# A change to a kernel

A Trainium2 kernel in Tile. Each change is traced through the code before it is run; then its result is given, and at the end why.

## The inputs

From the reference program:

~~~python
D_MODEL = 1024
BATCH = 1
SEQ = 512
DEPTH = 2
N_MIXERS = 2
N_POOL_LAYERS = (DEPTH + 1) // 2
N_ATTN_LAYERS = DEPTH // 2
ALPHA = (2.0 * DEPTH) ** 0.25
BETA = (8.0 * DEPTH) ** -0.25
LN_EPS = 1e-5
POOL_WINDOWS = (2, 4, 8, 16)
N_GROUPS = len(POOL_WINDOWS)
GROUP_W = D_MODEL // N_GROUPS
HEAD_DIM = 64
N_HEADS = D_MODEL // (2 * HEAD_DIM)
V_DIM = 2 * HEAD_DIM
D_ATTN = N_HEADS * V_DIM
Q_BLOCK = 128
NUM_BUCKETS = 32
MAX_EXACT = NUM_BUCKETS // 2
MAX_DISTANCE = 128
D_FF = ((int(math.ceil(8 * D_MODEL / 3)) + 255) // 256) * 256
kernel_name = "hybrid_pool_diffattn_deepnorm"
_drawn_inputs = setup_inputs
def setup_inputs(seed: int = 0) -> dict:
    key = jax.random.key(seed)
    ks = jax.random.split(key, 20)
    f32 = jnp.float32
    nrm = lambda k, s: jax.random.normal(k, s, f32)
    x = nrm(ks[0], (BATCH, SEQ, D_MODEL))
    pool_w = nrm(ks[1], (N_POOL_LAYERS, N_GROUPS, GROUP_W, GROUP_W)) * (GROUP_W ** -0.5) * BETA
    pool_scale = 1.0 + 0.02 * nrm(ks[2], (N_POOL_LAYERS, D_MODEL))
    w_qk = nrm(ks[3], (N_ATTN_LAYERS, D_MODEL, 2 * D_ATTN)) * (D_MODEL ** -0.5)
    w_v = nrm(ks[4], (N_ATTN_LAYERS, D_MODEL, D_ATTN)) * (D_MODEL ** -0.5) * BETA
    w_qkv = jnp.concatenate([w_qk, w_v], axis=-1)
    w_o = nrm(ks[5], (N_ATTN_LAYERS, D_ATTN, D_MODEL)) * (D_ATTN ** -0.5) * BETA
    lam_p = 0.1 * nrm(ks[6], (N_ATTN_LAYERS, 4, HEAD_DIM))
    subln_g = 1.0 + 0.02 * nrm(ks[7], (N_ATTN_LAYERS, V_DIM))
    rel_table = 0.5 * nrm(ks[8], (NUM_BUCKETS, N_HEADS))
    w_gate = nrm(ks[9], (DEPTH, D_MODEL, D_FF)) * (D_MODEL ** -0.5) * BETA
    w_up = nrm(ks[10], (DEPTH, D_MODEL, D_FF)) * (D_MODEL ** -0.5) * BETA
    w_down = nrm(ks[11], (DEPTH, D_FF, D_MODEL)) * (D_FF ** -0.5) * BETA
    ln_mix_g = 1.0 + 0.02 * nrm(ks[12], (DEPTH, D_MODEL))
    ln_mix_b = 0.02 * nrm(ks[13], (DEPTH, D_MODEL))
    ln_ffn_g = 1.0 + 0.02 * nrm(ks[14], (DEPTH, D_MODEL))
    ln_ffn_b = 0.02 * nrm(ks[15], (DEPTH, D_MODEL))
    return {"x": x, "pool_w": pool_w, "pool_scale": pool_scale, "w_qkv": w_qkv, "w_o": w_o,
            "lam_p": lam_p, "subln_g": subln_g, "rel_table": rel_table, "w_gate": w_gate,
            "w_up": w_up, "w_down": w_down, "ln_mix_g": ln_mix_g, "ln_mix_b": ln_mix_b,
            "ln_ffn_g": ln_ffn_g, "ln_ffn_b": ln_ffn_b}
def setup_inputs(seed=0):
    import zlib
    import numpy as np
    out = dict(_drawn_inputs(seed))
    spreads = {}
    factors = {'pool_scale': 8.0, 'subln_g': 8.0}
    for name, (base, spread) in spreads.items():
        noise = np.random.default_rng([zlib.crc32(name.encode()), seed]).standard_normal(out[name].shape)
        drawn = base * np.exp(spread * noise) if base else spread * noise
        out[name] = __import__('jax').numpy.asarray(drawn.astype(out[name].dtype))
    for name, factor in factors.items():
        out[name] = (out[name] * factor).astype(out[name].dtype)
    return out
~~~

## The kernel

This version passes the check below. Parts that the changes do not touch are left out, as marked.

~~~python
import math
from contextlib import ExitStack
import numpy as np
import concourse.bass as bass
import concourse.tile as tile
from concourse import mybir
from concourse._compat import with_exitstack
from concourse.masks import make_identity
F32 = mybir.dt.float32
F32R = mybir.dt.float32r
BF16 = mybir.dt.bfloat16
AF = mybir.ActivationFunctionType
ALU = mybir.AluOpType
P = 128
S = 512
D = 1024
FF = 2816
DEPTH = 2
KB = D // P
SB = S // P
FB = FF // P
HEADS = 8
HD = 64
WINDOWS = (2, 4, 8, 16)
GW = D // 4
ALPHA = (2.0 * DEPTH) ** 0.25
EPS = 1e-5
LAMBDA_INIT = 0.8 - 0.6 * math.exp(-0.3 * 1)
NUM_BUCKETS = 32
MAX_EXACT = 16
MAX_DISTANCE = 128
MASKED = -1.0e30
LINE = 640
OFF = [0, 128, 384, 768]
AOFF = [896, 256, 640, 0]
AW = 1408
NSC = 1280
WARM = 6
WBUFS = 6
RAWS = 5
HALF = FB // 2
EXTRA = 8
OUTER = ("P1", "Q5", "P6", "Q3", "P2", "P7", "Q4")
DOWN = ("P1", "Q5", "P6", "Q3", "P7", "P2", "Q4")
SPLIT = tuple(tuple(range(k, HALF)) for k in (2, 0))
SPARE = 9
# ... lines 47 to 53 stand in the diff
    nc = tc.nc
    keep = ctx.enter_context(tc.tile_pool(name="keep", bufs=1))
    ps = ctx.enter_context(tc.tile_pool(name="ps", bufs=8, space=bass.MemoryType.PSUM))
    dram = ctx.enter_context(tc.tile_pool(name="dram", bufs=1, space=bass.MemoryType.DRAM))
    def bank(name):
        return ps.tile([P, 512], F32, tag="bank", name=name)
    xt = keep.tile([P, 2, 2, KB, 256], F32R, name="xt")
    def region(name):
        return keep.tile([P, 8192], F32R, tag="region", name=name)
    pooled = region("pooled").rearrange("p (i k t) -> p i k t", i=2, k=KB)
    ph, pl = pooled[:, 0], pooled[:, 1]
    def weight_pair(name):
        return tuple(
            keep.tile([P, 1024], F32R, tag=f"w{q}", name=f"{name}{q}", bufs=WBUFS) for q in "hl"
        )
    first_pair = weight_pair("pw0")
    res = keep.tile([P, SB, D], F32, name="res")
    def load_x(s):
        nc.sync.dma_start(out=res[:, s, :], in_=x[s * P : (s + 1) * P, :])
    parts = {}
    raws = {}
    fetched = [0]
    divided = [0]
    total = wall.shape[0] + EXTRA + SPARE
    shift = []
    sources = {}
    def fetch(upto):
        while fetched[0] < min(upto, total):
            c = fetched[0]
            raw = keep.tile([P, 1024], F32, tag="raw", name=f"raw{c}", bufs=RAWS)
# ... lines 84 to 86 left out
            elif c in sources:
# ... lines 88 to 94 left out
    def split(dst_h, dst_l, src, scale=1.0, low=None):
        if scale != 1.0:
            nc.scalar.mul(dst_h, src, scale)
            nc.vector.scalar_tensor_tensor(
                dst_l, src, scale, dst_h.bitcast(F32), op0=ALU.mult, op1=ALU.subtract
            )
        else:
            nc.scalar.copy(dst_h, src)
            (low or nc.vector).tensor_tensor(dst_l, src, dst_h.bitcast(F32), op=ALU.subtract)
    def cast(upto):
        for c in range(divided[0], min(upto, total)):
            if c not in parts:
# ... lines 107 to 109 left out
                nc.scalar.copy(parts[c][0], raw)
    def ready(upto, low=None):
        while divided[0] < min(upto, total):
# ... lines 113 to 115 left out
            (low or nc.vector).tensor_tensor(l, raws.pop(c), h.bitcast(F32), op=ALU.subtract)
# ... lines 117 to 122 left out
        nc.tensor.matmul(acc, ah, bh, start=start, stop=False)
        nc.tensor.matmul(acc, ah, bl, start=False, stop=False)
        nc.tensor.matmul(acc, al, bh, start=False, stop=stop)
# ... lines 126 to 138 left out
    def load_gb(n, queue=nc.sync):
        gb = keep.tile([P, 2, D], F32, tag="gb", name=f"gb{n}")
        queue.dma_start(out=gb[:, 0, :], in_=lng[n : n + 1, :].broadcast_to([P, D]))
        queue.dma_start(out=gb[:, 1, :], in_=lnb[n : n + 1, :].broadcast_to([P, D]))
        gbs[n] = gb
    def residual(s, d, acc, scale=ALPHA):
        z = res[:, s, d * 512 : (d + 1) * 512]
        nc.vector.scalar_tensor_tensor(z, z, scale, acc, op0=ALU.mult, op1=ALU.add)
    stats = {}
    def stat(n, s, d):
        if (n, s) not in stats:
            stats[n, s] = keep.tile([P, 2, 6], F32, tag="st", name=f"st{n}_{s}", bufs=4)
        nc.vector.bn_stats(stats[n, s][:, d, :], res[:, s, d * 512 : (d + 1) * 512])
    scales = {}
    def spread_of(n, s):
        mv = keep.tile([P, 2], F32, tag="mv", name=f"mv{n}_{s}", bufs=2)
        nc.vector.bn_aggr(mv, stats.pop((n, s)))
        rs = keep.tile([P, 1], F32, tag="rs", name=f"rs{n}_{s}", bufs=2)
# ... lines 157 to 159 left out
        else:
            nc.vector.tensor_scalar(rs, mv[:, 1:2], scalar1=EPS, scalar2=None, op0=ALU.add)
            nc.gpsimd.tensor_tensor(rs, rs, mhalf, op=ALU.pow)
        scales[n, s] = (mv, rs)
    def norm(n, s, done=None):
        if (n, s) not in scales:
            spread_of(n, s)
        mv, rs = scales.pop((n, s))
        z = res[:, s, :]
        if not done:
            nc.vector.tensor_scalar(
                z, z, scalar1=mv[:, 0:1], scalar2=rs, op0=ALU.subtract, op1=ALU.mult
# ... lines 172 to 175 left out
        for c in halves:
            nc.vector.scalar_tensor_tensor(
                z[:, c], z[:, c], mv[:, 0:1], gb[:, 0, c], op0=ALU.subtract, op1=ALU.mult
            )
        for c in halves:
            nc.vector.scalar_tensor_tensor(
                z[:, c], z[:, c], rs, gb[:, 1, c], op0=ALU.mult, op1=ALU.add
            )
            done(s, c)
    def affine(n, s):
        z = res[:, s, :]
        gb = gbs[n]
        nc.vector.tensor_tensor(z, z, gb[:, 0, :], op=ALU.mult)
        nc.vector.tensor_tensor(z, z, gb[:, 1, :], op=ALU.add)
    turns = {}
    def turns_of(n, s):
        turns[n, s] = [bank(f"pt{n}_{s}_{i}") for i in range(2)]
        for kk in range(KB):
            nc.tensor.transpose(
                turns[n, s][kk // 4][:, kk % 4 * P : (kk % 4 + 1) * P],
                res[:, s, kk * P : (kk + 1) * P],
# ... lines 197 to 203 left out
    def turned_half(n, s, i, pt, y=None):
# ... lines 205 to 207 left out
        elif not own:
            y = keep.tile([P, 4, P], F32, tag="y", name=f"y{n}_{s}_{i}", bufs=2)
        for k in range(4):
            kk = 4 * i + k
            src = pt[:, k * P : (k + 1) * P]
            g, b = (t[:, n, kk : kk + 1] for t in (gT, bT))
            if own:
                nc.vector.tensor_scalar(
                    y[:, k, :], src, scalar1=g, scalar2=b, op0=ALU.mult, op1=ALU.add
# ... lines 217 to 223 left out
    def turned(n, s):
        for i, pt in enumerate(turns.pop((n, s))):
# ... lines 226 to 231 left out
    gsum = dram.tile([3, 4, P, 1024], F32, name="gsum")
    second_wall = wall.shape[0] - 3 * FB
    def gate_blocks(k):
        return [wall[second_wall + 4 * k + i] for i in range(4)]
    def gate_piece(k, p):
        b = gate_blocks(k)
        made = {"Q5": 0, "P6": 1, "P7": 2, "Q4": 3}
        return gsum[k, made[p]] if p in made else b[{"P1": 0, "P2": 3, "Q3": 2}[p]]
    def add_in_dram(dst, src):
        for j in range(2):
            c = slice(j * 512, (j + 1) * 512)
            nc.gpsimd.dma_start(out=dst[:, c], in_=src[:, c], accum_op=ALU.add)
    def copy_in_dram(dst, src):
        nc.gpsimd.dma_start(out=dst, in_=src)
    def sums_of(b11, b12, b21, b22, t1, t3, t4, t2):
        for step in (
            ((copy_in_dram, t1, b11), (copy_in_dram, t3, b12)),
            ((add_in_dram, t1, b12), (add_in_dram, t3, b22)),
            ((copy_in_dram, t2, t1),),
            ((add_in_dram, t2, b22),),
            ((copy_in_dram, t4, t2),),
            ((add_in_dram, t4, b21),),
        ):
            for f, dst, src in step:
                f(dst, src)
            yield
    def sums_ahead():
        chains = []
        for k in range(3):
            g11, g12, g22, g21 = gate_blocks(k)
            chains.append(sums_of(g11, g12, g21, g22, *(gsum[k, m] for m in (0, 2, 3, 1))))
# ... lines 263 to 270 stand in the diff
        nc.scalar.preload_act_table_set("silu_and_others")
        scrow = pp.tile([1, D], F32, name="scrow")
        nc.scalar.dma_start(out=scrow, in_=pscale)
        d0 = pp.tile([16, 4, 16], F32, name="d0")
        nc.scalar.dma_start(out=d0, in_=first)
        for c in (slice(0, 512), slice(512, D)):
            nc.sync.dma_start(out=res[:, 1, c], in_=x[P : 2 * P, c])
        load_x(0)
        fetch(1)
        load_x(2)
        fetch(2)
        load_x(3)
        still = pp.tile([P, P], F32, name="still")
        nc.vector.memset(still, 0.0)
        pick = pp.tile([P, P], F32R, name="pick")
        nc.vector.memset(pick.bitcast(F32), 0.0)
        for r in (0, 32):
            nc.vector.memset(pick[r : r + 1].bitcast(F32), 1.0)
        after = pp.tile([P, 144], F32, name="after")
        nc.gpsimd.iota(
            after, pattern=[[1, 144]], base=0, channel_multiplier=-1,
            allow_small_or_imprecise_dtypes=True,
        )
        nc.gpsimd.affine_select(
            out=after, in_=after, pattern=[[1, 144]], compare_op=ALU.is_ge, fill=1024.0,
            base=0, channel_multiplier=-1,
        )
        make_identity(nc, ident)
        srows = pp.tile([P, D], F32R, name="srows")
        for c in range(2):
            nc.gpsimd.memset(srows[:, c * 512 : (c + 1) * 512].bitcast(F32), 0.0)
# ... lines 302 to 317 left out
        for g, w in enumerate(WINDOWS):
            nc.vector.tensor_scalar(
                band[:, g, 0:144], after, scalar1=float(w), scalar2=1.0 / w, op0=ALU.is_lt, op1=ALU.mult
            )
        own = ident.unsqueeze(1).to_broadcast([P, 4, P])
        def split_scale(c):
            cc = slice(c * 512, (c + 1) * 512)
            nc.scalar.copy(srows[0:1, cc], scrow[:, cc])
# ... lines 326 to 329 left out
        nc.scalar.copy(edge, band[:, :, :144])
        split_scale(0)
        split_scale(1)
        nc.scalar.copy(edge[:16, :, 0:16], d0)
        made = {(i, g): bank(f"pool{i}_{g}") for i in range(2) for g in range(4)}
# ... lines 335 to 344 left out
        def scale_weights(c):
            raw = raws[c]
            for j in range(2):
                r = raw[:, j * 512 : (j + 1) * 512].rearrange("p (k e) -> p k e", k=2)
                by = (scale if c else spreads[0])[:, j * GW : (j + 1) * GW]
                nc.vector.tensor_tensor(
                    r, r, by.unsqueeze(1).to_broadcast([P, 2, GW]), op=ALU.mult
                )
        def pool_weights(c, between=lambda: None):
            h, l = weight_pair(f"pw{c}") if c else first_pair
            raw = raws.pop(c)
            cols = [slice(j * 512, (j + 1) * 512) for j in range(2)]
            for cc in cols:
                nc.scalar.copy(h[:, cc], raw[:, cc])
# ... lines 359 to 361 left out
            pw.append((h, l))
# ... lines 363 to 385 left out
        def mixed(s, *ds):
            if s not in mixes:
                mixes[s] = [bank(f"mix{s}_{d}") for d in range(2)]
            acc = mixes[s]
            for g in [2 * d + i for d in ds for i in range(2)]:
                h, l = pw[g // 2]
                o = acc[g // 2][:, (g % 2) * GW : (g % 2 + 1) * GW]
                for k in range(2):
                    kk = 2 * g + k
                    c0 = (g % 2) * 512 + k * GW
                    mm3(
                        o,
                        (ph[:, kk, s * P : (s + 1) * P], pl[:, kk, s * P : (s + 1) * P]),
# ... lines 399 to 411 left out
        nc.scalar.copy(scale, spreads[1])
# ... lines 413 to 425 left out
        nc.scalar.copy(tbh, tb)
        nc.scalar.copy(ohr, oh_)
# ... lines 428 to 438 left out
        nc.scalar.copy(parts[3][0], raws[3])
# ... lines 440 to 454 left out
        nc.scalar.copy(gbT.rearrange("p a n k -> p (a n k)"), pt[:, : lrows.shape[0]])
# ... lines 456 to 460 left out
        pts = [turns.pop((0, i)) for i in range(2)]
        second = pp.tile([P, 4, P], F32, name="second")
        split_turned(0, 0, turned_half(0, 0, 0, pts[0][0]))
        nc.vector.tensor_tensor(
            parts[3][1], raws.pop(3), parts[3][0].bitcast(F32), op=ALU.subtract
# ... lines 466 to 468 left out
        y = turned_half(0, 1, 1, pts[1][1], second)
# ... lines 470 to 482 left out
        line = pp.tile([HEADS, LINE], F32, name="line")
        far = pp.tile([HEADS, 1], F32, name="far")
        nc.scalar.copy(far, b1[:HEADS, P - 1 : P])
# ... lines 486 to 490 left out
    coming = sums_ahead()
    base = [2]
    ROWS = [slice(k, k + n) for k, n in PAIRS]
    def ffn(layer, late):
# ... lines 495 to 498 left out
        early_sums = layer > 0
        c1 = c0 + 2 * FB + SPARE * layer
        w1 = c1 - (EXTRA + SPARE) * layer
        tt = nc.vector.tensor_tensor
        with tc.tile_pool(name=f"ffn{layer}", bufs=1) as fp:
            hid = fp.tile([P, FB, S], F32, name=f"hid{layer}")
# ... lines 505 to 516 left out
            def fetch_item(j):
                p, i = items[j]
                w = 512 * PAIRS[i][1]
                t = keep.tile([P, 1024], F32, tag="raw", name=f"r{layer}_{j}", bufs=RAWS)[:, :w]
                src = {"P1": 0, "P2": 2, "Q3": 3}
                if p in src:
                    nc.sync.dma_start(out=t, in_=block(i, src[p]))
                else:
                    m = {"Q5": 0, "P6": 3, "P7": 1, "Q4": 2}[p]
                    nc.sync.dma_start(out=t, in_=tsum[m, i, :, :w])
                drops[j] = t
            def refill():
                while held[0] < RAWS:
                    if fetched[0] < c1:
                        fetch(fetched[0] + 1)
                    elif fetched_items[0] < len(items):
# ... lines 533 to 537 left out
            chunks, index, place, steps = [], {}, {}, []
            def step(kind, j):
                if kind == "cast" and steps and steps[-1][0] == "low":
                    steps.insert(len(steps) - 1, (kind, j))
                else:
                    steps.append((kind, j))
            def straight(c):
                step("cast", len(chunks))
                step("low", len(chunks))
                chunks.append((c, ()))
            if early_sums:
                for j, w in enumerate(FIRST):
                    place[w] = j
                    straight(c0 + j)
            for k in range(3 if early_sums else 0, HALF):
                j0 = index[k] = len(chunks)
                c = c0 + 4 * k + (SPARE if early_sums else 0)
                if k in split_pairs:
# ... lines 556 to 563 left out
                    ).split(", "):
                        steps.append((w[:-2], j0 + int(w[-1])))
# ... lines 566 to 575 left out
            while steps and steps[0][1] in finished:
                steps.pop(0)
            steps = [w for w in steps if w[1] not in finished]
            def advance(upto, strict=False):
                upto = min(upto, len(chunks))
                while not all(j in finished for j in range(upto)):
                    kind, j = steps.pop(1 if strict and steps[0][1] >= upto else 0)
                    c, pair = chunks[j]
                    refill()
                    t = raws[c]
                    if kind == "sum":
                        tt(t, raws[pair[0]], raws[pair[1]], op=ALU.add)
                    elif kind == "cast":
                        halves[j] = weight_pair(f"g{layer}_{j}")
                        nc.scalar.copy(halves[j][0], t)
                    else:
                        h, l = halves[j]
                        tt(l, t, h.bitcast(F32), op=ALU.subtract)
                        finished.add(j)
                    for d in set((c,) + pair):
                        if uses[d] == (kind, j):
                            raws.pop(d)
                            held[0] -= 1
            def ahead(upto):
                advance(upto)
# ... lines 601 to 612 left out
            def gated(f, pg, pu):
                sg = keep.tile([P, S], F32, tag="y", name=f"sg{layer}_{f}", bufs=2)
                nc.scalar.activation(sg, pg, AF.Silu)
                tt(hid[:, f, :], sg, pu, op=ALU.mult)
            def quarter(a, i, b):
                return xt[:, a, i, 4 * b : 4 * b + 4, :]
            def spare(row):
                return hid[:, row : row + 2, :].rearrange("p r (a t) -> p (r a) t", a=2)
            def sums_of_x():
                def high(m, t):
                    nc.scalar.copy(xs[:, m, 0], t)
                def low(m, t):
                    tt(xs[:, m, 1], t, xs[:, m, 0].bitcast(F32), op=ALU.subtract)
                if early_sums:
                    r0, r1, r2, r3 = (saved[a, i] for a in (1, 0) for i in range(2))
                    saved.clear()
                else:
                    r0, r1, r2, r3 = spare(4), spare(15), spare(6), spare(17)
                    for a, b, t in ((0, 0, r2), (0, 1, r3), (1, 0, r0), (1, 1, r1)):
                        tt(t, quarter(a, 0, b).bitcast(F32), quarter(a, 1, b).bitcast(F32), op=ALU.add)
                        if b:
                            yield
                tt(r1, r0, r1, op=ALU.subtract)
                high(0, r1)
                if early_sums:
                    yield
                    low(0, r1)
                tt(r0, r2, r0, op=ALU.subtract)
                if not early_sums:
                    high(2, r0)
                    yield
                tt(r2, r1, r2, op=ALU.subtract)
                high(1, r2)
                if early_sums:
# ... lines 647 to 649 left out
                yield
                if early_sums:
                    low(1, r2)
                    yield
                tt(r3, r3, r2, op=ALU.add)
                high(3, r3)
                low(2, r0)
                yield
                if not early_sums:
                    low(1, r2)
                    yield
                low(3, r3)
                yield
            terms = {}
            rows_of = hid.rearrange("p (j k) t -> p j k t", j=2)
            def term_slice(k):
                return slice(k % 2 * 512, (k % 2 + 1) * 512)
            def load_terms(k):
# ... lines 668 to 674 left out
                else:
                    t = keep.tile([P, 2, 2, 512], F32, tag="gb", name=f"b{layer}_{k}")
                for j in range(2):
                    nc.gpsimd.dma_start(out=t[:, j], in_=src[:, j])
                nc.gpsimd.dma_start(out=t[:, 0], in_=src[:, :, 1], accum_op=ALU.add)
                terms[k] = t
            def add_terms(k):
# ... lines 682 to 688 left out
                else:
                    t = keep.tile([P, 2, 2, 512], F32, tag="gb", name=f"b{layer}_{k}")
# ... lines 691 to 693 left out
                yield
                q(out=t[:, 0], in_=src[:, :, 1], accum_op=ALU.add)
                q(out=t[:, 1, 0], in_=src[:, 0, 1], accum_op=ALU.add)
                yield
                q(out=t[:, 1, 0], in_=src[:, 1, 1], accum_op=ALU.add)
                yield
# ... lines 700 to 703 left out
                owed.append((dst[2], src[:, 1, 0]))
                yield
            owed = []
            def settle():
                for dst, src in owed:
                    nc.gpsimd.dma_start(out=dst, in_=src, accum_op=ALU.add)
                owed.clear()
            def all_terms():
                for k in range(2 * AHEAD, HALF, 2):
                    for i, _ in enumerate(zip(*(add_terms(k) for k in range(k, min(k + 2, HALF))))):
                        if i == 0:
                            settle()
                        yield
                settle()
            def sum_terms(k):
                t = terms.pop(k)
                tt(t[:, 1, 1], t[:, 0, 0], t[:, 1, 1], op=ALU.add)
                tt(t[:, 1, 0], t[:, 1, 1], t[:, 1, 0], op=ALU.add)
                yield
                dst = tsum[:, k // 2, :, term_slice(k)].rearrange("(j r) p t -> p j r t", j=2)
                for j in range(2):
                    nc.scalar.dma_start(out=dst[:, j], in_=t[:, j])
                if k + 2 < HALF - 1:
                    load_terms(k + 2)
                if k == HALF - 2:
                    load_terms(HALF - 1)
            summed_rows = [0]
            behind = []
            def weight_sums():
                g = sum_terms(summed_rows[0])
                summed_rows[0] += 1
                next(g)
                behind.append(g)
            def sum_hidden(k):
                first, second = hid[:, k, :256], hid[:, k, 256:]
                a12, a22 = hid[:, k + HALF, :256], hid[:, k + HALF, 256:]
                u = fp.tile([P, 2, 256], F32, tag="u", name=f"u{layer}_{k}", bufs=1)
                v = fp.tile([P, 2, 2, 256], F32R, tag="v", name=f"v{layer}_{k}", bufs=2)
                tt(u[:, 0, :], first, second, op=ALU.subtract)
                tt(second, second, a22, op=ALU.subtract)
                tt(u[:, 1, :], a12, first, op=ALU.subtract)
                tt(u[:, 1, :], u[:, 1, :], second, op=ALU.add)
                yield
                nc.scalar.copy(v[:, :, 0, :], u)
                yield
# ... lines 749 to 754 stand in the diff
                        behind.remove(g)
            def split_item(j):
                w = 512 * PAIRS[items[j][1]][1]
                if final and j >= 30 and j % 3 == 2:
                    free = xt[:, j // 3 % 2, j // 6 % 2].rearrange("p k t -> p (k t)")
                    h, l = (free[:, o : o + w] for o in (0, 1024))
                else:
                    h, l = (t[:, :w] for t in weight_pair(f"d{layer}_{j}"))
                split(h, l, drops.pop(j))
                made[j] = (h, l)
            def left(j):
                p, i = items[j]
                r, m = ROWS[i], PAIRS[i][1]
                o = 2 * (j % 2)
                t = xs[:, j // 2 % 4, :, o : o + m, :]
                if p in ("P7", "Q3"):
                    nc.gpsimd.dma_start(out=t.bitcast(F32), in_=ssum[:, 0 if p == "P7" else 1, :, r, :])
                else:
                    q = slice(r.start + HALF, r.stop + HALF)
                    src = {
                        "P1": hid[:, r, :256], "Q5": hid[:, r, 256:], "P6": hid[:, r, :256],
                        "P2": hid[:, q, :256], "Q4": hid[:, q, 256:],
                    }[p]
                    if p == "P6":
                        tt(src, hid[:, r, 256:], src, op=ALU.subtract)
                    split(t[:, 0], t[:, 1], src)
                made[j] += (t[:, 0], t[:, 1])
            def prepare(upto, lefts):
                while prepared[0] < min(upto, len(items)):
                    refill()
                    split_item(prepared[0])
                    held[0] -= 1
                    prepared[0] += 1
                while prepared[1] < min(lefts, len(items)):
                    left(prepared[1])
                    prepared[1] += 1
            def plain(f):
                k = f // 2
                j = index[k] + 2 * (f % 2)
                a = (bank(f"g{layer}_{f}"), bank(f"u{layer}_{f}"))
                for i in range(2):
                    product(a[i], j + i, 0, S)
                    ahead(j + i + 5)
                    next(sums, None)
                    catch_up()
                gated(order[f], *a)
# ... lines 801 to 808 stand in the diff
                    "P2": [quarter(0, i, 1) for i in range(2)],
                    "Q4": [quarter(1, i, 1) for i in range(2)],
                }
                for m, p in enumerate(("Q5", "P6", "P7", "Q3")):
                    lefts[p] = [xs[:, m, i] for i in range(2)]
                rows = hid[:, k : k + HALF + 1 : HALF, :]
                first, second = rows[:, :, :256], rows[:, :, 256:]
                def both(t):
                    return t.rearrange("p (f t) -> p f t", f=2)
                def tile_of(i):
                    if first_pairs and i == 0:
                        return hid[:, (6, 7, 17)[k], :]
                    return keep.tile([P, S], F32, tag="y", name=f"sg{layer}_{k}_{i}", bufs=2)
                def run(p):
                    j = place[k, p]
                    if names[p] not in banks:
                        banks[names[p]] = bank(f"{names[p]}{layer}_{k}")
                    acc = banks[names[p]]
                    h, l = halves[j]
                    xh, xl = lefts[p]
                    for f in range(2):
                        o = acc[:, f * 256 : (f + 1) * 256]
                        for kk in range(4):
                            c = slice((4 * f + kk) * P, (4 * f + kk + 1) * P)
# ... lines 833 to 845 stand in the diff
                    elif p == "Q5":
                        nc.scalar.copy(second, acc)
                    elif p == "P6":
                        nc.scalar.copy(first, acc)
                    elif p == "Q3":
                        tt(first, acc, first, op=ALU.subtract)
                    elif p == "P7":
# ... lines 853 to 879 stand in the diff
                    tt(both(tiles[0]), both(banks["B"]), both(tiles[0]), op=ALU.add)
                def silu():
                    nc.scalar.activation(tiles[0], tiles[0], AF.Silu)
                return run, gate_sum, silu
            early = 6 if early_sums else 3
            sums = sums_of_x()
            if early_sums:
                for i in range(2):
                    saved[1, i] = spare(4 + 11 * i)
                chain = all_terms()
                runs = [strassen(k) for k in range(3)]
                for j, (k, p) in enumerate(FIRST):
                    runs[k][0](p)
                    if j < 2:
                        advance(5 + j, True)
                        late[0, j]()
# ... lines 896 to 908 stand in the diff
                load_terms(1)
                for lo in (0, 256):
                    for f in range(early):
                        for i in range(2):
                            product(accs[f][i], 2 * f + i, lo, lo + 256)
                            if not lo and (f, i) in late:
                                late[f, i]()
                            if not lo and f + i:
                                advance(6, True)
                                next(sums, None)
                        if lo:
                            advance(2 * f + 6)
                            gated(order[f], *accs[f])
                            catch_up()
                            next(sums, None)
                            if f < 2:
                                weight_sums()
                            if f == 1:
                                behind.append(sum_hidden(0))
                plain(early)
            for k in range(3 if early_sums else 2, HALF):
                run, _, _ = strassen(k)
                for p in GATE:
                    run(p)
            load_gb(n - 1)
            while behind:
                catch_up()
            fetched[0] = divided[0] = c1 + FB
            def store(s, c):
                nc.sync.dma_start(out=out[s * P : (s + 1) * P, c], in_=res[:, s, c])
            def add_to(s, d, acc, scale=1.0, op=ALU.add):
                z = res[:, s, d * 512 : (d + 1) * 512]
                nc.vector.scalar_tensor_tensor(z, z, scale, acc, op0=ALU.mult, op1=op)
            def multiply(j, accs, which):
                p, i = items[j]
                wh, wl, h, l = made[j]
                first = p in ("P1", "Q5", "P2") and i == 0
# ... lines 946 to 958 left out
            def gained(s, d):
                c = slice(d * 512, (d + 1) * 512)
                tt(res[:, s, c], res[:, s, c], gbs[n - 1][:, 0, c], op=ALU.mult)
            def shifted(s, d):
                c = slice(d * 512, (d + 1) * 512)
                added = s < 2 or d == 1
                nc.vector.scalar_tensor_tensor(
                    res[:, s, c], gbs[n - 1][:, 1, c], ALPHA if added else 1.0, res[:, s, c],
                    op0=ALU.mult, op1=ALU.add,
                )
            gains = {
                ("P1", 1): [(0, 0)], ("P1", 3): [(1, 0)],
                ("Q5", 0): [(2, 1)], ("Q5", 1): [(3, 1)], ("P6", 3): [(0, 1)], ("P6", 4): [(1, 1)],
                ("P7", 3): [(2, 0)], ("P7", 4): [(3, 0)],
            }
            shifts = {
                ("Q3", 0): [(0, 1)], ("Q3", 1): [(1, 1)], ("Q3", 2): [(2, 1)], ("P7", 0): [(3, 1)],
                ("P7", 1): [(0, 0)], ("P7", 2): [(1, 0)], ("P7", 3): [(2, 0)], ("P7", 4): [(3, 0)],
# ... lines 977 to 980 left out
            for p in DOWN:
                j0 = DOWN.index(p) * len(PAIRS)
                if p in ("P1", "Q5", "P2"):
                    banks[p] = [bank(f"{p}_{layer}_{s}") for s in range(2)]
                accs = banks[{"P1": "P1", "Q5": "Q5", "Q3": "Q5", "P2": "P2"}.get(p, "P1")]
                together = len(PAIRS) - (tail if p == "Q4" else 0)
                for i in range(together):
# ... lines 988 to 990 left out
                    if p == "Q4":
# ... lines 992 to 1007 left out
                if final and p == "P7":
                    load_gb(n, nc.gpsimd)
                for s in range(2):
                    if p == "P1":
                        add_to(s, 0, accs[s], ALPHA)
                    elif p == "Q5":
                        add_to(2 + s, 1, accs[s], ALPHA)
                    elif p == "P6":
                        add_to(s, 1, accs[s], ALPHA, op=ALU.subtract)
                    elif p == "Q3":
                        add_to(s, 1, accs[s])
                        stat(n, s, 1)
                    elif p == "P7":
                        add_to(2 + s, 1, accs[s], op=ALU.subtract)
                        stat(n, 2 + s, 1)
                    elif p == "P2":
                        add_to(s, 0, accs[s])
                        stat(n, s, 0)
                    elif p == "Q4":
# ... lines 1027 to 1037 left out
    def attention(late):
        n = 2
        with tc.tile_pool(name="attn", bufs=1) as ap:
# ... lines 1041 to 1054 left out
            def scalars():
                lj = ap.tile([P, HD], F32, name="lj")
                le = ap.tile([P, 2], F32, name="le")
                for i in range(2):
                    nc.vector.tensor_tensor_reduce(
                        out=lj, in0=lp[:, 2 * i, :], in1=lp[:, 2 * i + 1, :], op0=ALU.mult,
                        op1=ALU.add, scale=1.0, scalar=0.0, accum_out=le[:, i : i + 1],
# ... lines 1062 to 1064 left out
                nc.vector.tensor_scalar(
                    nlam, le[:, 1:2], scalar1=le[:, 0:1], scalar2=-LAMBDA_INIT,
                    op0=ALU.subtract, op1=ALU.add,
                )
                nc.vector.tensor_scalar(
                    gcol, gcol, scalar1=1.0 - LAMBDA_INIT, scalar2=None, op0=ALU.mult
# ... lines 1071 to 1077 left out
            quads = {
                "P1": (0, 0), "Q3": (1, 1), "P2": (1, 0),
            }
            sums = {"Q5": 0, "P6": 1, "P7": 2, "Q4": 3}
# ... lines 1082 to 1084 left out
            def outer_sums(h):
                for m, src, add in (
# ... lines 1087 to 1092 left out
                )[h]:
                    if add:
                        nc.gpsimd.dma_start(out=wsum[m], in_=src, accum_op=ALU.add)
# ... lines 1096 to 1099 left out
            for p in OUTER:
                if p == "P7":
# ... lines 1102 to 1111 left out
            shift.append((c, EXTRA))
            for k, p in FIRST:
                sources[c] = gate_piece(k, p)
                c += 1
            shift.append((c, SPARE))
# ... lines 1117 to 1139 left out
            def values(h):
# ... lines 1141 to 1145 left out
                return vh, vl, started.pop(h)
# ... lines 1147 to 1176 left out
            def start_scores(h):
                soft[h] = [ap.tile([P, NSC], F32, tag=f"p{c}", name=f"p{c}_{h}") for c in range(2)]
# ... lines 1179 to 1182 left out
            def score_block(h, q):
                (qh, ql), (kh, kl) = qk[h, "q"], qk[h, "k"]
                mn, sm, _ = mid[h]
                w = (q + 1) * P
                wide = max(w, 256)
                accs = [bank(f"s{h}_{q}_{c}") for c in range(2)]
# ... lines 1189 to 1195 left out
                for c in range(2):
                    p = soft[h][c][:, OFF[q] : OFF[q] + w]
                    nc.vector.tensor_tensor_reduce(
                        out=p, in0=accs[c][:, :w], in1=biases[h][:, w - 1 :: -1] if w < S else biases[h][:, ::-1],
                        op0=ALU.add, op1=ALU.min, scale=1.0, scalar=3.0e38,
# ... lines 1201 to 1206 left out
            def combine(h, q):
                _, sm, w1 = mid[h]
# ... lines 1209 to 1211 left out
                nc.vector.tensor_scalar(
                    p1[:, r], p1[:, r], scalar1=sm[:, q, 1:2], scalar2=nlam,
                    op0=ALU.mult, op1=ALU.mult,
                )
                nc.vector.scalar_tensor_tensor(
                    p0[:, r], p0[:, r], sm[:, q, 0:1], p1[:, r], op0=ALU.mult, op1=ALU.add
                )
            def transposed(h):
                a = soft.pop(h)[0]
                for nb, ks in enumerate(((0,), (3, 1), (2,))):
                    pt = bank(f"at{h}_{nb}")
                    o = 0
                    for k in ks:
# ... lines 1225 to 1231 left out
                    at = AOFF[ks[0]] + (P if ks[0] == 3 else 0)
# ... lines 1233 to 1263 left out
            def scaled(h, between=lambda: None):
                acc, rs = outs[h]
                full = kept[:, h, :] if h < 3 else rs
                nc.vector.scalar_tensor_tensor(full, acc, gcol, rs, op0=ALU.mult, op1=ALU.mult)
                w = 256 if h < 3 else S
                oh, ol = (slots[h if h < 6 else 16 + h][:, i, :w] for i in range(2))
                nc.scalar.copy(oh, full[:, :w])
# ... lines 1271 to 1275 left out
            def head_sums(j, rs):
                if not ysum:
                    ysum.append(keep.tile([P, 4, 2, 256], F32R, tag="gb", name="ysum"))
                tt = nc.vector.tensor_tensor
                t = keep.tile([P, 2, 256], F32, tag="y", name=f"hs{j}", bufs=2)
                first, second = kept[:, j, :256], kept[:, j, 256:]
                tt(t[:, 0], second, rs[:, 256:], op=ALU.subtract)
                tt(t[:, 1], first, second, op=ALU.subtract)
                tt(first, t[:, 0], first, op=ALU.subtract)
                tt(second, rs[:, :256], first, op=ALU.add)
# ... lines 1286 to 1293 left out
            def left(p, j, s):
                r = slice(s % 2 * P, s % 2 * P + P)
                if p in ("P6", "Q3"):
                    i = 6 * (p == "Q3") + j
                    return tuple(late_sums[:, i + 3 * e, r] for e in range(2))
                if p == "Q5":
                    return tuple(ysum[0][:, j, e, r] for e in range(2))
                if p == "P7":
                    return tuple(slots[j][:, e, 256 + r.start : 256 + r.stop] for e in range(2))
                h = j + (3 if p in ("P2", "Q4") else 0)
                o = 256 if p == "Q4" else 0
# ... lines 1305 to 1311 left out
            def outer(p, s, acc):
                for j in range(3):
                    w = parts[places[p] + j // 2]
                    o = j % 2 * 512
                    gather(
                        acc, left(p, j, s), tuple(t[:, o : o + 512] for t in w),
                        p in ("P1", "Q5", "P2") and j == 0,
# ... lines 1319 to 1328 left out
            for h in range(HEADS):
# ... lines 1330 to 1342 left out
                if h + 1 < HEADS:
                    load_bias(h + 1)
                if 0 < h < 7:
                    outer_sums(h - 1)
                next(coming, None)
                accs = [bank(f"{nm}{h}") for nm in "qk"]
                w = take(2)
                if h == 0:
                    query(accs[0], w[0], 0, 256)
                    late()
                    query(accs[1], w[1], 0, 256)
                ready(where[0] + 1)
                query(accs[0], w[0], 256 if h == 0 else 0, 512)
                split_query(h, "q", accs[0])
                if h > 0:
                    transposed(h - 1)
                query(accs[1], w[1], 256 if h == 0 else 0, 512)
                if h == 0:
                    split_query(h, "k", accs[1])
                    start_values(1, 0)
                ready(where[0] + (5 if h == HEADS - 1 else 2))
                if h > 0:
                    split_query(h, "k", accs[1])
                ready(where[0] + (6 if h == HEADS - 1 else 3))
                if h == HEADS - 1:
                    split_sums(0)
                if h > 0:
                    mix(h - 1)
                next(coming, None)
                start_scores(h)
# ... lines 1373 to 1378 stand in the diff
                combine(h, 2)
            a = [bank(f"woA{s}") for s in range(2)]
            for s in range(2):
                outer("P1", s, a[s])
                z = res[:, s, :512]
                nc.vector.scalar_tensor_tensor(z, z, ALPHA, a[s], op0=ALU.mult, op1=ALU.add)
            combine(HEADS - 1, 3)
            last = HEADS - 1
            def added(s, d, acc, scale=1.0, op=ALU.add):
                z = res[:, s, d * 512 : (d + 1) * 512]
                nc.vector.scalar_tensor_tensor(z, z, scale, acc, op0=ALU.mult, op1=op)
            root(last - 1)
            c = [bank(f"woC{s}") for s in range(2)]
            for s in range(2):
                outer("Q5", s, c[s])
            ready(cw + 7)
            outer("P6", 0, a[0])
            for s in range(2):
                added(2 + s, 1, c[s], ALPHA)
            split_sums(1)
            ready(cw + 8)
            transposed(last)
            outer("P6", 1, a[1])
            scaled(last - 1)
            outer("Q3", 0, c[0])
            ready(cw + 9)
            for s in range(2):
                added(s, 1, a[s], ALPHA, ALU.subtract)
            ready(cw + 10)
            mix(last)
            outer("Q3", 1, c[1])
# ... lines 1410 to 1413 left out
            for s in range(2):
                outer("P2", s, b[s])
# ... lines 1416 to 1430 left out
            outer("P7", 0, a[0])
# ... lines 1432 to 1435 left out
            outer("P7", 1, a[1])
# ... lines 1437 to 1450 left out
            for s in (2, 3):
                outer("Q4", s, a[s - 2])
# ... lines 1453 to 1491 left out
def layout(w):
# ... lines 1493 to 1497 left out
    pieces.append(pw.reshape(2, 2, 2, P, GW).transpose(0, 3, 1, 2, 4).reshape(2, P, 1024))
    def ffn(layer):
        g = cols(w["w_gate"][layer], P)
        u = cols(w["w_up"][layer], P)
        for k in range(HALF):
            f = [k, k + HALF]
            if k in SPLIT[layer]:
                halves = [m[f][:, :, h : h + 4] for m, h in ((g, 0), (u, 0), (u, 4), (g, 4))]
                pieces.append(np.stack(halves).transpose(0, 2, 1, 3, 4).reshape(4, P, 1024))
            else:
                pieces.append(np.stack([g[f], u[f]], 1).reshape(4, P, 1024))
        d = w["w_down"][layer].reshape(2, HALF, P, 2, 512)
        for k, n in PAIRS:
            q = d[:, k : k + n].transpose(0, 3, 2, 1, 4)
            if n == 2:
                pieces.append(q.reshape(4, P, 1024))
            else:
                pieces.append(q.reshape(2, 2, P, 512).transpose(0, 2, 1, 3).reshape(2, P, 1024))
    ffn(0)
    qkv = w["w_qkv"][0]
    q = cols(qkv[:, :D], P).reshape(HEADS, P, 1024)
    k = cols(qkv[:, D : 2 * D], P).reshape(HEADS, P, 1024)
    v = cols(qkv[:, 2 * D :], 256)
    v = v.reshape(4, P, 2, 1024).transpose(0, 2, 1, 3)
    for h in range(HEADS):
        if h % 2 == 0:
            pieces.append(v[h // 2])
        pieces.append(np.stack([q[h], k[h]]))
    pieces.append(w["w_o"][0].reshape(HEADS, P, D))
    ffn(1)
    return np.ascontiguousarray(np.concatenate(pieces, 0))
def kernel(**inputs):
    import concourse.bacc as bacc
    from concourse.bass_utils import run_bass_kernel_spmd
    w = {k: np.asarray(v) for k, v in inputs.items()}
    first, onehot = constants()
    arrays = {
# ... lines 1535 to 1540 left out
        "in_lng": np.ascontiguousarray(
            np.stack([w["ln_mix_g"], w["ln_ffn_g"]], 1).reshape(2 * DEPTH, D)
        ),
        "in_lnb": np.ascontiguousarray(
            np.stack([w["ln_mix_b"], w["ln_ffn_b"]], 1).reshape(2 * DEPTH, D)
# ... lines 1546 to 1552 left out
    args = [
        nc.dram_tensor(n, a.shape, mybir.dt.from_np(a.dtype), kind="ExternalInput").ap()
        for n, a in arrays.items()
    ]
    args.append(nc.dram_tensor("out", (S, D), F32, kind="ExternalOutput").ap())
# ... lines 1558 to 1560 left out
    return r.results[0]["out"].reshape(1, S, D)
~~~

## The check

Each version is built for the chip and then run in the instruction-level simulator with its race detector on. The run must end, and the outputs must be finite and agree with the reference within bounds. A version can fail by a data race, a semaphore race, a deadlock, NaN or inf, wrong values, a read of memory that it has not written, or a refusal by the build. The simulator fills memory that was never written with NaN and refuses most reads of bytes that still belong to an earlier tile. Tile gives a tile its slot at its first write; tiles of one tag take their slots in the order in which the code first writes them, while other ready work may be reordered; a deadlock over slots is found when the kernel is built. The race detector takes semaphore waits and drains, with what follows from them, as order. Queue order serves between TensorE's matmuls and transposes, except in the row-tile case below; on another engine it does not order a compute instruction's write after an earlier compute instruction's read, whatever the distance. It also counts as data races, when nothing orders them, two engines on one PSUM bank and 32-partition quadrant, reads included; two matmuls from different row tiles of one tiling mode into one bank and quadrant; and two Pool instructions in which different Q7 cores both read or both write the same 16 partitions, the cores being counted from each operand's start partition. A wait on an engine's compute instruction covers its earlier compute instructions. Most reads of SBUF or PSUM bytes last written under another tensor's name are refused, padding included.

## Change 1, to the kernel above

~~~diff
--- before.py
+++ after.py
@@ -47,7 +47,8 @@
 AHEAD = 2
 GATE = ("P1", "Q5", "P6", "Q3", "P7", "P2", "Q4")
 FIRST = [(k, p) for k in range(3) for p in ("P1", "P2")]
-FIRST += [(k, p) for p in ("Q5", "P6", "P7", "Q3", "Q4") for k in range(3)]
+FIRST += [(k, "Q4") for k in range(3)]
+FIRST += [(k, p) for ks in ((0, 1), (2,)) for p in ("Q5", "P6", "P7", "Q3") for k in ks]
 PAIRS = [(0, 2), (2, 2), (4, 2), (6, 2), (8, 2), (10, 1)]
 @with_exitstack
 def trunk(ctx, tc, x, wall, pscale, lam_p, subln, table, lng, lnb, first, onehot, out):
@@ -263,8 +264,8 @@
         for i in range(AHEAD):
             c = wall.shape[0] - FB + 4 * i
             chains.append(sums_of(*(wall[c + j] for j in range(4)), *(tsums[1][m, i] for m in range(4))))
-        for group in (chains[:3], chains[3:]):
-            for _ in zip(*group):
+        for i in range(0, len(chains), 2):
+            for _ in zip(*chains[i : i + 2]):
                 yield
     ctx.enter_context(tc.manual_schedule())
     with tc.tile_pool(name="pool", bufs=1) as pp:
@@ -749,6 +750,10 @@
                 tt(v[:, :, 1, :], u, v[:, :, 0, :].bitcast(F32), op=ALU.subtract)
                 yield
                 nc.scalar.dma_start(out=ssum[:, :, :, k, :], in_=v.bitcast(F32))
+            owing = []
+            def in_turn():
+                while owing:
+                    yield from owing.pop(0)
             def catch_up():
                 for g in list(behind):
                     if next(g, g) is g:
@@ -801,8 +806,10 @@
                 if f % 2:
                     behind.append(sum_hidden(k))
             def strassen(k):
-                names = {"P1": "A", "P6": "A", "P7": "A", "Q4": "A", "Q5": "C", "Q3": "C", "P2": "B"}
                 first_pairs = early_sums and k < 3
+                names = {"P1": "A", "P6": "A", "P7": "A", "Q4": "D" if first_pairs else "A", "Q5": "C", "Q3": "C", "P2": "B"}
+                opening = ("P1", "Q5", "P2", "Q4") if first_pairs else ("P1", "Q5", "P2")
+                closing = ("Q4", "Q3", "P2", "P7") if first_pairs else ("Q4", "Q3", "P2")
                 banks, tiles = {}, {}
                 lefts = {
                     "P1": [quarter(0, i, 0) for i in range(2)],
@@ -833,13 +840,14 @@
                             for e, (w, x) in enumerate(((h, xh), (h, xl), (l, xh))):
                                 nc.tensor.matmul(
                                     o, w[:, c], x[:, kk, :],
-                                    start=p in ("P1", "Q5", "P2") and f + kk + e == 0,
-                                    stop=p in ("Q4", "Q3", "P2") and (f, kk, e) == (1, 3, 2),
+                                    start=p in opening and f + kk + e == 0,
+                                    stop=p in closing and (f, kk, e) == (1, 3, 2),
                                     skip_group_check=True,
                                 )
                     acc = both(acc)
                     if first_pairs and p in ("P1", "P2"):
                         return
+                    g1 = None
                     if p == "P1":
                         tiles[0] = tile_of(0)
                         nc.scalar.copy(both(tiles[0]), acc)
@@ -853,27 +861,36 @@
                         tt(second, second, acc, op=ALU.subtract)
                     elif p == "P2":
                         tt(both(tiles[0]), acc, both(tiles[0]), op=ALU.add)
-                    else:
+                    elif not first_pairs:
                         g1 = tile_of(1)
                         nc.scalar.activation(both(g1), acc, AF.Silu)
+                    elif first_pairs:
+                        tiles[1] = hid[:, (18, 8, 19)[k], :]
+                        nc.scalar.copy(both(tiles[1]), acc)
+                    if first_pairs and p == "P7":
+                        g1 = tile_of(1)
+                        tt(both(g1), acc, both(tiles[1]), op=ALU.add)
+                        nc.scalar.activation(g1, g1, AF.Silu)
+                        tt(second, both(g1), second, op=ALU.mult)
                     if j >= early:
                         ahead(j + 6)
                         catch_up()
-                        if early_sums and j > 10:
+                        if early_sums and j > 9:
                             next(chain, None)
                     if not early_sums and k == split_pairs[0] and p == "P1":
                         weight_sums()
                     if p == "P2":
                         nc.scalar.activation(tiles[0], tiles[0], AF.Silu)
-                    elif p == "Q4":
+                    elif p == ("Q3" if first_pairs else "Q4"):
                         tt(first, both(tiles[0]), first, op=ALU.mult)
-                        tt(second, both(g1), second, op=ALU.mult)
+                        if not first_pairs:
+                            tt(second, both(g1), second, op=ALU.mult)
                         if not early_sums and k < HALF - 1:
                             weight_sums()
                         if not first_pairs:
                             behind.append(sum_hidden(k))
-                        elif k == 0:
-                            behind.append(w for i in range(3) for w in sum_hidden(i))
+                        else:
+                            owing.append(sum_hidden(k))
                 def gate_sum():
                     tiles[0] = tile_of(0)
                     nc.scalar.copy(both(tiles[0]), both(banks["A"]))
@@ -896,13 +913,15 @@
                     if j == 1:
                         nc.scalar.preload_act_table_set("silu_and_others")
                     if 2 <= j < early:
-                        advance(j + 3, True)
-                    if j in (3,4,5,8,10):
+                        advance(j + 5, True)
+                    if j in (4,5,6,8,9):
                         next(sums)
-                    if j in (2,4,6):
-                        runs[(2,4,6).index(j)][1]()
-                    if p == "P7":
+                    if j in (3,5,7):
+                        runs[(3,5,7).index(j)][1]()
+                    if p == "P6":
                         runs[k][2]()
+                    if p == "Q3" and k in (1, 2):
+                        behind.append(in_turn())
             else:
                 accs = [(bank(f"g{layer}_{f}"), bank(f"u{layer}_{f}")) for f in range(early)]
                 load_terms(0)
@@ -1373,6 +1392,8 @@
                 score_block(h, 0)
                 score_block(h, 1)
                 combine(h, 0)
+                if h >= 5:
+                    next(coming, None)
                 score_block(h, 2)
                 combine(h, 1)
                 score_block(h, 3)
~~~

### Trace

1. Hunks in order.
- `FIRST`: Q4 moves to j=6,7,8. Then j=9..16 are (0,Q5),(1,Q5),(0,P6),(1,P6),(0,P7),(1,P7),(0,Q3),(1,Q3), and j=17..20 are (2,Q5),(2,P6),(2,P7),(2,Q3).
- `sums_ahead`: the chains go in pairs (0,1), (2,3), (4); this touches `gsum` and `tsums[1]`.
- `owing`/`in_turn`: deferred `sum_hidden`, tags `u`, `v`.
- `strassen`: Q4 of the first pairs gets its own bank "D", with new start and stop sets.
- Q4 is copied to `hid` rows 18, 8, 19; the Silu of g1 moves to P7; the product into `first` moves to Q3; `next(chain)` starts at j>9.
- Driver: `advance(j + 5)`, `next(sums)` at 4,5,6,8,9, `gate_sum` at 3,5,7, `silu` after P6.
- Attention: one more `next(coming, None)` for h>=5.

2. Arithmetic. Before, bank A held P1+P6+P7+Q4 when Silu read it. Now D holds Q4 alone, is copied by `nc.scalar.copy(both(tiles[1]), acc)`, and at P7 `tt(both(g1), acc, both(tiles[1]), op=ALU.add)` adds A = P1+P6+P7: the same sum. `second` is Q5 (copy of C), minus A at P7, then times g1; the P7 branch subtracts before the new block multiplies. `first` is the copy of A after P6, then `C - first` at Q3, then times `tiles[0]`. Does Q3 still follow Q5 and P6, and P7 follow P6? For k=0: Q5 j=9, P6 11, P7 13, Q3 15; for k=2: 17, 18, 19, 20. Both orders hold. `start` on Q4 opens D; C is opened by Q5 and read at Q5 before Q3 adds. Each `tt` has one PSUM input at most, on VectorE.

3. `gate_sum` and `silu`. k=0 needs P1 (j=0) and P2 (j=1), and runs after j=3; k=1 needs j=2,3 and runs after j=5; k=2 needs j=4,5 and runs after j=7. It reads A before P6 adds at j=11, 12, 18. `silu` runs after j=11, 12, 18, ahead of the Q3 products at 15, 16, 20, once per k.

4. PSUM slots, tag `bank`, 8 slots. First writes: A0, B0, A1, B1 (j=0..3), A2, B2, D0, D1 (j=4..7), D2 (8), C0 (9), C1 (10), C2 (17). B0 is free after the `gate_sum` at j=3, B1 after j=5, B2 after j=7; each D is free after its copy. Live at j=5: A0, A1, B1, A2, B2, five. At j=7: A0, A1, A2, B2, D1. At j=10: A0, A1, A2, C0, C1. Five at most, plus the `turns` banks of `late` at j<2, a stretch in which `FIRST` is unchanged. No slot cycle forms here.

5. New `hid` rows. `tiles[0]` uses 6, 7, 17; `saved[1, i] = spare(4 + 11 * i)` uses 4-5 and 15-16; the first pairs write rows 0,11 / 1,12 / 2,13. Rows 18, 8, 19 meet none of these. Row 18 is next written by k=7, row 8 and row 19 by k=8, long after the reads at j=13, 14, 19. Each is written by the Q4 copy under the name `hid` before P7 reads it. Whether `add_terms` parks data in `hid` through `rows_of` is in lines 682-688, left out.

6. `sums_of_x` with `early_sums`. next 1: `high(0)`. next 2: `low(0, r1)`, `high(1, r2)`, then lines 647-649, left out, up to a yield. If that is the printed `yield` alone: next 3 `low(1)`, next 4 `high(3)`, `low(2)`, next 5 `low(3)`. The calls come after runs j=4,5,6,8,9. Q5 reads `xs[:,0]` at j=9, done after j=5. P6 reads slot 1 at j=11, P7 slot 2 at j=13, Q3 slot 3 at j=15; all five calls are past after j=9. The count of calls is five in both versions. Q4 at j=6 reads `quarter(1, i, 1)` of `xt`; its writer is `late[...]` at j<2 or earlier code, lines not printed, and P2 at j=1 reads the sister quarter `(0, i, 1)`.

7. Weight pairs, `WBUFS = 6`. `advance(j + 5, True)` after run j casts chunks up to j+4: at j=2 chunks to 6, with 0..2 consumed, so 3..6 are live, four. At j=5 chunks to 9; `ahead(j + 6)` from j=6 on casts to 11 with 7..11 live, five, and the swapped cast order adds one, six of six, released by matmuls already issued. `place` follows `FIRST`, and `sources[c] = gate_piece(k, p)` follows the same list, so chunk and piece agree.

8. DRAM order: is `gsum[k, 3]` (Q4, t2, complete at the fourth step) written before its fetch is traced, now that Q4 is chunk 6..8? `sums_of` yields 6 times. Old: 6+6 = 12 calls. New: three groups, 18 calls. Attention gives two per head, 16, plus three for h=5,6,7: 19. Calls 1-6 (h=0..2) finish chains 0,1. Call 7 (h=3) finds chain 0 exhausted, enters group (2,3) and does its step 1; calls 7-12 end at h=5, second call. Call 13 (h=5, third) starts chain 4; 14,15,16 are h=6, 17,18 are h=7. Call 18 is step 6. All of `gsum` is traced by h=5 and the first `AHEAD` blocks of `tsums[1]` by h=7. `ready` in the head loop reaches `where[0] + 6` at h=7, after call 12. Without the added calls chain 4 would stop at step 4; the line `if h >= 5: next(coming, None)` closes that.

9. `in_turn`. `owing` gets k=0 at j=15 and k=1 at j=16; the driver appends `in_turn()` after j=16. `sum_hidden` takes four nexts: three yields and the DMA. `catch_up` at j=17,18,19 does three steps of k=0; at j=20 the DMA, then the pop of k=1 and its first step. k=2 is then owed and a second `in_turn()` is appended.

10. Two generators now run together. k=3 P1: generator 1 copies u1 into v1; generator 2 pops k=2, takes u2 (`bufs=1`) and writes it. u1 still has one reader untraced, `tt(v[:, :, 1, :], u, ...)`, on VectorE, traced at k=3 Q5 after the write of u2 on VectorE. Can the write of u2 wait for a later VectorE instruction? u2 gets its slot at first write, when u1 is released, and that release depends on the later `tt`. That `tt` depends on the copy of u1 only, not on u2, so free reordering would resolve it. The kernel, though, enters `tc.manual_schedule()`; if that holds VectorE to traced order, the write of u2 stands ahead of the instruction that frees its slot. The old line `(w for i in range(3) for w in sum_hidden(i))` kept the three strictly serial.

11. Recount of step 10. `catch_up` sits under `if j >= early` and precedes `owing.append`. After j=16 none has run on generator 1. j=17: yield 1; j=18: yield 2; j=19: yield 3; j=20: DMA of k=0, u1 written. `ahead` has lines 601-612 left out and may hold further calls; on the printed lines k=1 is one step in when generator 2 starts, so u2 is first written one step before the last read of u1. With one extra step per run k=1 would be done by j=20; nothing printed supplies it.

12. Weighing. Steps 2-8 close. The open fault is the overlap on tag `u` with one slot: u2 written on VectorE before u1's last VectorE read. Under a fixed order this is a slot cycle found at build time; under reordering the version passes, its riskiest new access then being the read of rows 18, 8, 19, closed by the Q4 copy. The printed trace shows the overlap in traced order, and the manual schedule makes the deadlock the likelier forecast.

Verdict before the run: it deadlocks (chance of passing: 36 in 100).

### Result

The version deadlocked.

~~~text
DeadlockException: Deadlock detected!
Tile u1_2_7423 (needed by I-7425, InstTensorTensor from kernel.py::743) is waiting for a slot of tag 'u' of pool 'ffn1' (bufs=1); all of that tag's slots are held by u1_1_7383.
Tile raw137_7499 (needed by I-7500, InstDMACopy from kernel.py::94) is waiting for a slot of tag 'raw' of pool 'keep' (bufs=5); all of that tag's slots are held by raw129_7064, raw133_7217, raw134_7303, raw135_7419, raw136_7461.
If the tiles on a line above must be live at the same time, raise bufs= for their tag or give some of them another tag.
  line 1579, in kernel: with tile.TileContext(nc) as tc:
~~~

## Trying a fix

Steps 10 and 11 found it: the second `in_turn()` makes I-7425 write u1_2_7423 while u1_1_7383 holds the only `u` slot. The wait of raw137_7499 likely follows from the blocked VectorE. The first `in_turn()` still runs at j=20 and can take k=2.

~~~diff
--- before.py
+++ after.py
@@ -921,5 +921,5 @@
                     if p == "P6":
                         runs[k][2]()
-                    if p == "Q3" and k in (1, 2):
+                    if p == "Q3" and k == 1:
                         behind.append(in_turn())
             else:
~~~

On the printed calls, `u` for k=1 is written at j=20 and for k=2 at P6 of k=3; k=2 finishes at P2, before Q4 appends `sum_hidden(3)`. The one generator is unfinished when `owing` receives k=2, so none is lost. The remaining risk is a fault the build error hid, such as parked terms in `hid` rows 18, 8 or 19, or a `raw` cycle of its own; both look less likely than a pass. Chance of passing: 77 in 100.

The patched version passed the check.

The pass confirms that one `in_turn()` carries all three sums without a slot cycle on `u`; the patched version was not run on a chip. The patch cures the fault and gives up only the overlap of `sum_hidden(2)` with `sum_hidden(1)`. The `raw` wait is gone too, which fits its being a consequence.

## Why change 1 failed

The rule comes from the message and the code: a tag cannot have more tiles live than it has slots, and under `tc.manual_schedule()` a first write that waits for a slot must not stand ahead, on its own engine, of the read that frees it. Before the change, tag `u` had the same `bufs=1`, and one generator ran the three `sum_hidden` calls in series.

On a chip. The build stops while the instructions are being ordered, so no program exists and nothing reaches a chip.

The trace in hindsight. Steps 9 to 11 decided it: they counted the `catch_up` calls on the printed lines. Step 8 is false in one point: `*(gsum[k, m] for m in (0, 2, 3, 1))` binds to `t1, t3, t4, t2`, so `gsum[k, 3]` is `t4`, complete at the sixth step, not `t2` at the fourth. Its conclusion stands, since it counted all six steps of the three `gsum` chains as traced by call 12, at h=5. The result settles the doubts of steps 10 and 11: the order was not rearranged around the wait, and the unprinted part of `ahead` did not finish k=1 in time. That free reordering would pass is not run. The trace did not foresee the `raw` line. Steps 5, 6, 8 and 11 rested on left-out lines, and steps 10 and 12 on a guess about `tc.manual_schedule()`. The patched version keeps the code of steps 2 to 8 and passes the check.

To carry over. When a change lets generators be stepped in turn and they take tiles of one tag, count the steps by hand against the tag's slots. Where all the slots are taken, check that the next tile's first write does not stand ahead, on its own engine, of an instruction that the release of a slot needs.
